# A change to a kernel

A Trainium2 kernel in raw Bass. Each change is traced through the code before it is run; then its result is given, and at the end why.

## The inputs

From the reference program:

~~~python
D_MODEL = 2048
BATCH = 1
SEQ = 256
DEPTH = 2
DEC_BATCH = 1
DEC_SEQ = 32
PAST_LEN = 256
CHUNK = 64
N_MIXERS = 2
N_LRU_LAYERS = (DEPTH + 1) // 2
N_POOL_LAYERS = DEPTH // 2
D_RNN = D_MODEL
LRU_HEADS = 8
LRU_BLOCK = D_RNN // LRU_HEADS
CONV_WIDTH = 4
LRU_C = 8.0
POOL_WINDOWS = (2, 4, 8, 16)
POOL_GROUPS = 4
POOL_GROUP_DIM = D_MODEL // POOL_GROUPS
POOL_STATE = max(POOL_WINDOWS) - 1
MOE_GROUPS = 4
MOE_EXPERTS_PER_GROUP = 4
N_EXPERTS = MOE_GROUPS * MOE_EXPERTS_PER_GROUP
MOE_TOP_K = 2
D_EXPERT = 512
DEEPNORM_ALPHA = (2.0 * DEPTH) ** 0.25
DEEPNORM_BETA = (8.0 * DEPTH) ** -0.25
LN_EPS = 1e-5
kernel_name = "hawk_pool_hmoe_stream_step"
F32 = jnp.float32
~~~

The reference program's inputs, by name, type and shape:

~~~text
x_prompt: float32 [1, 256, 2048]
x_sample: float32 [1, 32, 2048]
state_lru_h: float32 [1, 1, 2048]
state_lru_conv: float32 [1, 1, 3, 2048]
state_pool: float32 [1, 1, 15, 2048]
lru_w_in: float32 [1, 2048, 4096]
lru_conv_w: float32 [1, 4, 2048]
lru_conv_b: float32 [1, 2048]
lru_w_a: float32 [1, 8, 256, 256]
lru_b_a: float32 [1, 8, 256]
lru_w_x: float32 [1, 8, 256, 256]
lru_b_x: float32 [1, 8, 256]
lru_lambda: float32 [1, 2048]
lru_w_out: float32 [1, 2048, 2048]
pool_w: float32 [1, 4, 512, 512]
pool_scale: float32 [1, 2048]
ln_g: float32 [2, 2, 2048]
ln_b: float32 [2, 2, 2048]
moe_router_g_w: float32 [2, 2048, 4]
moe_router_g_b: float32 [2, 4]
moe_router_e_w: float32 [2, 2048, 16]
moe_router_e_b: float32 [2, 16]
moe_w_gate_up: float32 [2, 16, 2048, 1024]
moe_w_down: float32 [2, 16, 512, 2048]
~~~

## The kernel

This version passes the check below. Parts that the changes do not touch are left out, as marked.

~~~python
import numpy as np
import concourse.bass as bass
from concourse import mybir
from contextlib import ExitStack
F32 = mybir.dt.float32
F32R = mybir.dt.float32r
I32 = mybir.dt.int32
ALU = mybir.AluOpType
ACT = mybir.ActivationFunctionType
AX = mybir.AxisListType
D = 2048
KD = D // 128
TP, TS = 256, 32
T = TP + TS
TILES = [(0, 128), (128, 128), (256, 32)]
HEADS = 8
CW = 4
TG = TP + TS + CW - 1
SEAM = TP + CW - 2
UX = TG + CW - 1
NG, NE = 4, 4
FE = 512
KF = FE // 128
W = 96
ES = 64
MORE = (T - 1) // ES
FLAT = NG - 1
WINS = NG + MORE
OUTSIDE = float(1 << 20)
# ... lines 30 to 38 left out
PER_WIN = 24
C_POOL = C_MOE0 + NG * PER_WIN
C_MOE1 = C_POOL + NG
NPART, PART = 4, 1024
PARTS_CHUNK = SLOT // PART
PARTS_WIN = PER_WIN * PARTS_CHUNK
# ... lines 45 to 60 left out
PLACES_AT = 24
NV = 2 + 2 * NE
ROW_BANK = (0, 1, 2, 3, 7, 5)
# ... lines 64 to 69 stand in the diff
    return PARTS_LRU + PARTS_OUT + l * NG * PARTS_WIN
def slot_of(n):
    return (n + SLOT0) % NSLOT
# ... lines 73 to 80 left out
        self.eng, self.sem, self.n, self.i, self.per = eng, sem, 0, None, 0
# ... lines 82 to 89 left out
def encoder_step(nc, A, O):
    ctx = ExitStack()
    with ctx:
        def sb(name, shape, dt=F32):
            return ctx.enter_context(nc.sbuf_tensor(name, shape, dt))
        def sem(name):
            return ctx.enter_context(nc.semaphore(name))
        with nc.sbuf_tensor("ring_lo", [128, NSLOT, SLOT], F32R) as ring_lo:
            pass
        ring = sb("ring", [128, NSLOT, SLOT])
        xT = sb("xT", [128, KD, T])
        z = xT
        with nc.sbuf_tensor("ylo", [128, KD, T], F32R) as ylo:
            pass
        xtok = sb("xtok", [128, 3, D])
        arena = sb("arena", [128, 12 * TG])
        prmT = sb("prmT", [128, 24 * KD])
# ... lines 107 to 115 left out
        before = sb("before", [128, 128])
        iota_i = sb("iota_i", [128, 128], I32)
        iota_f = sb("iota_f", [128, 128])
# ... lines 119 to 125 stand in the diff
        cst = sb("cst", [128, KD, 8])
        cstT = sb("cstT", [128, 128])
        half_ba = sb("half_ba", [128, KD])
# ... lines 129 to 160 left out
        dst_now = sb("dst_now", [128, 2], I32)
# ... lines 162 to 168 left out
        ps = ctx.enter_context(nc.psum_tensor("ps", [128, 8, 512], F32))
        def carve(tensor, at, *shape):
            n = int(np.prod(shape))
            v = tensor[:, at:at + n]
            names = " ".join("abc"[:len(shape)])
            kw = {"abc"[i]: s for i, s in enumerate(shape[1:], 1)}
            return v.rearrange(f"p ({names}) -> p {names}", **kw) if len(shape) > 1 else v
        with nc.sbuf_tensor("work", [128, NPART * PART], F32) as work:
            pass
        whi = sb("whi", [128, NPART, PART], F32R)
        with nc.sbuf_tensor("xsel", [128, KD * NE * ES], F32) as xsel_f:
            pass
        operands = sb("operands", [128, KD * T], F32R)
        yhi = carve(operands, 0, KD, T)
        xsel = carve(xsel_f, 0, KD, NE * ES)
        up = carve(work, 0, FE)
        act = carve(work, FE, 2, KF * W)
        sel = carve(work, 1280, NE, ES)
        spread_to = carve(work, 1536, NE, W)
        slot_iota = carve(work, 1920, WINS * W)
        slot_gate = carve(work, 2688, WINS * NE)
        slot_rank = carve(work, 2720, (WINS + 1) * NE)
        slot_tok = carve(work, 2756, WINS, 2)
        slot_f = carve(work, 2772, 2, WINS)
        members = carve(work, 2788, 3, NG + NG * NE)
        rslot = carve(work, 2848, NE)
        last_block = carve(work, 3584, 512)
        Gh = members[:, :, 0:NG]
        th = carve(arena, 0, FE)
        P = carve(arena, FE, 3, WINS * W)
        XS, ZS = xtok[0:W, 0, :], xtok[0:W, 1, :]
        prow = carve(sqm, 0, 3, 128)
        xTf = xT[:, :, :].rearrange("p k t -> p (k t)")
        ln_row = [xTf[0:W, i * D:(i + 1) * D] for i in range(2)]
        res_row = [ln_row, [arena[0:W, FE:FE + D], xtok[0:W, 2, :]]]
        wg_row = arena[0:2 * KD, 0:512].rearrange("k (p g) -> k p g", g=4)
        we_row = arena[0:2 * KD, 512:2560].rearrange("k (p g) -> k p g", g=16)
        pstrow = arena[0:120, 2560:2816].rearrange("r (a p) -> r a p", a=2)
        prow_out = arena[0:PT, 0:D]
        UC, GG, GS, TR, TX, AA = [carve(arena, i * 2 * TG, 2, TG) for i in range(6)]
        TL = carve(sqm, 0, 2, TG)
        sq_last = [sqm[:, 0:T], sqm[:, T:2 * T], uext[:, 0, 0:T], uext[:, 1, 0:T]]
        sq_of = {0: [arena[:, i * T:(i + 1) * T] for i in range(KD - 4)] + sq_last, 2: sq_last * (KD // 4)}
# ... lines 212 to 219 stand in the diff
        ring_ready = [sem(f"ring_ready{i}") for i in range(NSLOT)]
        chunks_done = sem("chunks_done")
        hi_ready, lo_ready, parts_used = sem("hi_ready"), sem("lo_ready"), sem("parts_used")
# ... lines 223 to 238 left out
        z_ready = {i: sem(f"z_ready{i}") for i in (0, 2)}
# ... lines 240 to 246 left out
        x_ready = {1: sem("x_ready1")}
# ... lines 248 to 280 left out
        rows_out = [sem(f"rows_out{i}") for i in two]
        vrow = [sem(f"vrow{i}") for i in two]
        vscale = [sem(f"vscale{i}") for i in two]
# ... lines 284 to 290 stand in the diff
        out_st = sem("out_st")
        w_in = A["lru_w_in"][0].rearrange("(k p) e -> p k e", p=128)
        w_a = A["lru_w_a"].rearrange("l h i j -> (l h i j)")
        w_x = A["lru_w_x"].rearrange("l h i j -> (l h i j)")
# ... lines 295 to 301 stand in the diff
            return ring[:, slot_of(n), :]
        def xlo_block(k):
            slot, at = (SLOT0 + 2) % NSLOT if k < XLO_SPLIT else (SLOT0 + 5) % NSLOT, 1024 + (k % XLO_SPLIT) * T
# ... lines 305 to 309 left out
        def _(eng):
            xp, xs = A["x_prompt"][0], A["x_sample"][0]
            for i, (t0, m) in enumerate(TILES):
                src = xp[t0:t0 + m, :] if t0 < TP else xs
                eng.dma_start(xtok[0:m, i, :], src).then_inc(x_in[i], 16)
            def lru_slot_free(n):
                if n % 3 < 2:
                    eng.wait_ge(parts_used, NPART + (n // 3) * PARTS_HEAD + (n % 3 + 1) * PARTS_CHUNK)
                else:
                    eng.wait_ge(chunks_done, n // 3 + 1)
            for h in range(HEADS):
                for j in range(3):
                    n = 3 * h + j
                    dst = ring_at(n)
                    if n >= NSLOT:
                        lru_slot_free(n - NSLOT)
                    if j < 2:
                        col = h * 256 + (D if j == 0 else 0)
                        eng.dma_start(dst.rearrange("p (k c) -> p k c", c=256), w_in[:, :, col:col + 256])\
                           .then_inc(ring_ready[slot_of(n)], 16)
                    else:
                        for a, w in enumerate((w_a, w_x)):
                            src = w[h * (256 * 256):(h + 1) * (256 * 256)].rearrange("(k p j) -> p k j", k=2, p=128)
                            eng.dma_start(dst[:, a * 512:(a + 1) * 512].rearrange("p (k j) -> p k j", k=2), src)\
                               .then_inc(ring_ready[slot_of(n)], 16)
            for i in range(N_OUT):
                n = C_OUT + i
                if i < NSLOT:
                    lru_slot_free(n - NSLOT)
                    if i == 2:
                        eng.wait_ge(parts_used, NPART + PARTS_LRU)
                else:
                    eng.wait_ge(parts_used, NPART + PARTS_LRU + (i - NSLOT + 1) * PARTS_CHUNK)
                eng.dma_start(ring_at(n).rearrange("p (k c) -> p k c", c=256), w_out[:, :, i * 256:(i + 1) * 256])\
                   .then_inc(ring_ready[slot_of(n)], 16)
            def parts_before(l, p):
                return NPART + parts_base(l) + p * PARTS_CHUNK
            def window_loads(l, group, seq, base, first=False):
                def snap(v):
                    return v if isinstance(v, int) else eng.snap(v)
                n = base
                for kind, e in WINDOW_ORDER:
                    for c in range(CHUNKS_OF[kind]):
                        w, per_expert = (gu_w[l], D * 2 * FE) if kind == "gu" else (dn_w[l], FE * D)
                        at = snap(group * (NE * per_expert) + (e * per_expert + c * 128 * SLOT))
                        p = n - base
                        if p >= NSLOT:
                            eng.wait_ge(parts_used, snap(seq * PARTS_WIN + parts_before(l, p - NSLOT + 1)))
                        elif first and l == 1 and p >= NSLOT - NG:
                            eng.wait_ge(chunks_done, HEADS + (p - 1))
                        else:
                            last = p - NSLOT + (NG if first and l == 1 else 0)
                            eng.wait_ge(parts_used, snap(seq * PARTS_WIN + parts_before(l, last + 1)))
                        src = w[bass.ds(at, 128 * SLOT)].rearrange("(p f) -> p f", p=128)
                        dst = ring_at(n)
                        eng.dma_start(dst, src).then_inc(ring_ready[slot_of(n)], 16)
                        n += 1
            extra = 0
            for l, base in enumerate((C_MOE0, C_MOE1)):
                if l == 1:
                    for g in range(NG):
                        n = C_POOL + g
                        need = eng.snap(extra * PARTS_WIN + parts_before(1, g - NSLOT + 1))
                        eng.wait_ge(parts_used, need)
                        eng.dma_start(ring_at(n)[:, 0:2048].rearrange("p (k j) -> p k j", k=4), pool_w[g])\
                           .then_inc(ring_ready[slot_of(n)], 16)
                window_loads(l, 0, extra, base, first=True)
                for w in range(1, NG):
                    window_loads(l, w, w if l == 0 else w + extra, base)
                eng.wait_ge(route_ready[l], 1)
                n_win = eng.value_load(route_i[0:1, l, 0:1], min_val=NG, max_val=NG + MORE)
                with eng.If(n_win > NG):
                    with eng.Fori(NG, n_win) as w:
                        g = eng.value_load(route_i[0:1, l, bass.ds(w - (NG - 1), 1)], min_val=0, max_val=NG - 1)
                        window_loads(l, g, eng.snap(w + extra), base)
                with eng.Else():
                    eng.nop()
                if l == 0:
                    extra = eng.snap(n_win - NG)
                    n = base + PER_WIN - 1
# ... lines 390 to 397 stand in the diff
            eng.memset(before[:, :], 1.0).then_inc(consts, 1)
            eng.memset(ones[:, :], 1.0).then_inc(consts, 1)
            eng.memset(share[:, :], 1.0 / (32 * D)).then_inc(consts, 1)
# ... lines 401 to 407 left out
            def moe(l):
                def fetch(turn):
                    eng.wait_ge(x_out[l], 48)
                    eng.wait_ge(src_ready[l], turn)
                    eng.indirect_dma_start(xtok[:, 0, :], None, x_rows[l], bass.IndirectOffsetOnAxis(src_now[:, 0:1], 0),
                                           bounds_check=T - 1, oob_is_err=False).then_inc(rows_in[l], 16)
                def put(turn=None):
                    if turn is None:
                        eng.wait_ge(rows_last[l], 1)
                    else:
                        eng.wait_ge(x_out[l], 48)
# ... lines 419 to 425 stand in the diff
                                               bounds_check=TP - 1, oob_is_err=False).then_inc(rows_out[l], 16)
                        eng.indirect_dma_start(O["y_sample"][0], bass.IndirectOffsetOnAxis(dst_now[0:W, 1:2], 0), ZS, None,
                                               bounds_check=TS - 1, oob_is_err=False).then_inc(rows_out[l], 16)
# ... lines 429 to 438 left out
                n_win = eng.value_load(route_i[0:1, l, 0:1], min_val=NG, max_val=NG + MORE)
                with eng.Fori(FLAT + 2, n_win + 2) as turn:
# ... lines 441 to 443 left out
                return n_win
            eng.wait_ge(head_done, HEADS)
            eng.wait_ge(parts_used, NPART + PARTS_LRU)
# ... lines 447 to 449 left out
            n_win = moe(1)
            eng.wait_ge(rows_out[1], eng.snap(n_win * 32))
            eng.wait_ge(rows_in[1], eng.snap(n_win * 16 + 16))
        @block.scalar
        def _(eng):
            for l in two:
                eng.dma_start(arena[l * KD:(l + 1) * KD, 0:512],
                              A["moe_router_g_w"][l].rearrange("(k p) g -> k (p g)", p=128)).then_inc(wr_in, 16)
                eng.dma_start(arena[l * KD:(l + 1) * KD, 512:2560],
# ... lines 459 to 470 left out
            rows(V_LNG, A["ln_g"].rearrange("l j (b p) -> (l j b) p", p=128))
            rows(V_LNB, A["ln_b"].rearrange("l j (b p) -> (l j b) p", p=128))
# ... lines 473 to 475 left out
            def evacuate_x(which, to_feature, part):
                for n in part:
# ... lines 478 to 480 left out
                    t0, m = TILES[i]
# ... lines 482 to 493 left out
            def high_part(p):
# ... lines 495 to 498 left out
                eng.wait_ge(parts_used, p + 1)
# ... lines 500 to 503 left out
            for q in range(4):
                eng.activation(yhi[:, 4 * q:4 * q + 4, :], xT[:, 4 * q:4 * q + 4, :], ACT.Copy).then_inc(xs_hi, 1)
# ... lines 506 to 514 left out
            eng.activation(prmT[:, 0:336], ps[:, 7, 0:336], ACT.Copy).then_inc(init_cp, 1)
# ... lines 516 to 519 left out
            for h in range(HEADS):
                if h == 1:
# ... lines 522 to 525 left out
                    for t0, m in TILES:
                        eng.dma_start(n_rows[t0:t0 + m, :].rearrange("t (a c) -> t a c", c=256),
                                      place[0:m, 0:256].unsqueeze(1).to_broadcast([m, D // 256, 256])).then_inc(back_in, 16)
# ... lines 529 to 533 left out
                eng.wait_ge(parts_used, NPART + h * PARTS_HEAD + PARTS_CHUNK)
# ... lines 535 to 541 left out
                eng.wait_ge(parts_used, NPART + (h + 1) * PARTS_HEAD)
# ... lines 543 to 568 left out
            def squares(n, blocks):
                for k in blocks:
                    eng.wait_ge(z_ready[n], k + 1)
# ... lines 572 to 574 left out
            for p in range(NPART, PARTS_OUT):
# ... lines 576 to 585 left out
            def moe(l):
# ... lines 587 to 589 left out
                def rows(i):
                    t0, m = TILES[i]
                    evacuate_x(1 + l, False, range(4 * i, 4 * i + 4))
                    eng.wait_ge(tr_act[1 + l], 4 * i + 4)
                    eng.dma_start(x_rows[l][t0:t0 + m, :], xtok[0:m, i, :]).then_inc(x_out[l], 16)
# ... lines 595 to 601 left out
                if l == 0:
# ... lines 603 to 605 left out
                    dst = [O["lru_conv_prompt"][0, 0, k] for k in range(3)] + [O["lru_conv_sample"][0, 0, k] for k in range(3)]
                    dst += [O["lru_h_prompt"][0, 0], O["lru_h_sample"][0, 0]]
                    for j, o in enumerate(dst):
# ... lines 609 to 611 left out
                for dst, name in zip(res_row[l][l:], ("ln_g", "ln_b")[l:]):
                    eng.dma_start(dst, A[name][l, 0:1, :].to_broadcast([W, D])).then_inc(ln_row_in, 16)
                if l == 1:
                    for i, name in enumerate(("ln_g", "ln_b")):
                        eng.dma_start(ln_row[i], A[name][1, 1:2, :].to_broadcast([W, D])).then_inc(ln_row_in, 16)
                base = C_MOE0 if l == 0 else C_MOE1
                def even_rows(w, q):
                    eng.wait_ge(rows_turned[l], w * PAIRS + (q + 1))
                    for b in range(2):
                        k = 2 * q + b
# ... lines 622 to 629 stand in the diff
                    eng.wait_ge(zvar_ready[l], done)
                    eng.activation(zr[0:W, :], zr[0:W, :], ACT.Sqrt).then_inc(zstd_ready[l], 1)
                def normalise(done, done_sem):
                    if l == 0:
                        eng.wait_ge(znorm_ready[l], done)
                        eng.activation(ZS, ZS, ACT.Identity, scale=zr[0:W, :], bias=zn[0:W, :]).then_inc(done_sem, 1)
                def window(w, first=False, own=False, ahead=False):
# ... lines 637 to 647 stand in the diff
                        spread(w)
                        normalise(w, rows_ready[l])
                    eng.wait_ge(act_turned[l], w * (NE + 1) + 1)
                    eng.activation(spread_to[0:ES, :, :], ps[0:ES, 7, 0:NE * W].rearrange("p (e s) -> p e s", e=NE),
                                   ACT.Copy).then_inc(act_ready[l], 1)
                    for e in range(NE):
                        eng.wait_ge(parts_used, seq * PARTS_WIN + (parts0 + GU_END[e]))
# ... lines 655 to 657 left out
                        eng.activation(act[:, e % 2, :], ps[:, 6 + e % 2, 0:KF * W], ACT.Copy).then_inc(act_ready[l], 1)
                        if e == 0 and first and l == 1:
                            eng.wait_ge(slots_full[l], 3)
                            eng.dma_start(res_row[1][0], A["ln_g"][1, 0:1, :].to_broadcast([W, D])).then_inc(ln_row_in, 16)
# ... lines 662 to 667 left out
                    window(w, first=w == 0, ahead=w < FLAT - 1)
                eng.wait_ge(route_ready[l], 1)
                n_win = eng.value_load(route_i[0:1, l, 0:1], min_val=NG, max_val=NG + MORE)
# ... lines 671 to 678 stand in the diff
                    eng.wait_ge(znorm_ready[0], n_win)
                    for q in range(2):
                        c = slice(q * 512, (q + 1) * 512)
                        eng.activation(ZS[:, c], ZS[:, c], ACT.Identity, scale=zr[0:W, :], bias=zn[0:W, :])\
                           .then_inc(rows_last[0], 1)
                    for k in range(0, KD, 2):
                        eng.wait_ge(back_turned, k + 1)
                        g, b = (V_LNG + 1) * KD + k, (V_LNB + 1) * KD + k
                        eng.activation(xT[:, k, :], ps[:, BACK_BANK[k % 8], 0:T], ACT.Identity, scale=prmT[:, g:g + 1],
                                       bias=prmT[:, b:b + 1]).then_inc(x_ready[1], 1)
# ... lines 689 to 705 left out
        def _(eng):
            mm = nc.tensor.matmul
            eng.wait_ge(consts, 8)
            def transpose_x(which, to_feature, part=range(12)):
                for n in part:
                    i, q = n // 4, n % 4
                    t0, m = TILES[i]
# ... lines 713 to 720 left out
                    for b in range(4):
                        k = 4 * q + b
                        if to_feature:
                            last = nc.tensor.transpose(ps[:, 4 + n % 4, b * 128:b * 128 + m],
                                                       xtok[0:m, i, k * 128:(k + 1) * 128], ident[0:m, 0:m])
                        else:
                            last = nc.tensor.transpose(ps[0:m, ROW_BANK[n % 6], b * 128:(b + 1) * 128],
                                                       xT[:, k, t0:t0 + m], ident[:, :])
# ... lines 729 to 747 left out
            for h in range(HEADS):
                for j in range(2):
# ... lines 750 to 754 left out
                    for q in range(PARTS_CHUNK):
# ... lines 756 to 767 left out
                        last.then_inc(parts_used, 1)
# ... lines 769 to 815 left out
            for i in range(N_OUT):
                n = C_OUT + i
                if i >= 2:
                    eng.wait_ge(z_ready[0], 2 * (i - 1))
# ... lines 820 to 828 left out
                for q in range(PARTS_CHUNK):
# ... lines 830 to 843 left out
                    last.then_inc(parts_used, 1)
# ... lines 845 to 847 left out
            def moe(l):
# ... lines 849 to 889 left out
                def window(w, first=False, own=False, ahead=False):
                    seq = w if l == 0 else w + pe_extra[0]
# ... lines 892 to 902 left out
                    for i, (kind, e, q) in enumerate(WINDOW_PARTS):
# ... lines 904 to 907 left out
                        if first and i == OVER_AT:
                            eng.wait_ge(oh_ready[l], 2)
                            for a in range(3):
                                for j in range(a + 1):
                                    mm(ps[:, 4, a * NG:(a + 1) * NG], (before if j == a else ones)[:, :],
                                       r4[4][:, j, :], start=(j == 0), stop=(j == a))
                            for j in range(3):
                                last = mm(ps[:, 4, 3 * NG:4 * NG], ones[:, :], r4[4][:, j, :],
# ... lines 916 to 934 left out
                        if i % PARTS_CHUNK == 0:
                            eng.wait_ge(ring_ready[slot_of(n)], seq * 64 + ready_at(n))
                        if i == SLOT_GT_AT - 1:
                            eng.wait_ge(sel_ready[l], w * 2 + 2)
                        wt = ring_at(n)[:, (i % PARTS_CHUNK) * PART:(i % PARTS_CHUNK + 1) * PART]
                        if kind == "gu":
# ... lines 941 to 943 left out
                            for half in range(2):
                                last = mm(ps[half * ES:(half + 1) * ES, e % 2, :], xsel[:, k, e * ES:(e + 1) * ES],
                                          wt[:, half * 512:(half + 1) * 512], start=(k == 0), stop=(k == KD - 1),
                                          tile_position=(0, half * ES))
                        else:
# ... lines 949 to 951 left out
                            if e == 0 and q == 0:
                                if first:
# ... lines 954 to 962 stand in the diff
                                              wt[:, d * 512:(d + 1) * 512], start=start, stop=stop, tile_position=(0, rows))
                        last.then_inc(parts_used, 1)
# ... lines 965 to 967 left out
                n_win = eng.value_load(route_i[0:1, l, 0:1], min_val=NG, max_val=NG + MORE)
                with eng.Fori(FLAT, n_win) as w:
                    window(w, own=True)
                if l == 0:
                    pe_extra.append(eng.snap(n_win - NG))
                    eng.wait_ge(back_in, 96)
                    def rows_back(k):
                        for j, i in enumerate((0, 2)):
                            mm(ps[:, BACK_BANK[k % 8], j * 128:(j + 1) * 128], xtok[:, i, k * 128:(k + 1) * 128], ident[:, :],
                               start=(j == 0), stop=False)
                    for k in range(5):
                        rows_back(k)
                    eng.wait_ge(z_done[0], eng.snap(n_win * 4 + 4))
# ... lines 981 to 986 stand in the diff
                        if k in (0, 4):
                            eng.wait_ge(rows_last[0], k // 4 + 1)
                        elif k in (8, 12):
                            eng.wait_ge(z_done[0], eng.snap(n_win * 4 + (k // 4 + 3)))
                        zk, bank = xtok[:, 1, k * 128:(k + 1) * 128], BACK_BANK[k % 8]
                        mm(ps[:, bank, 0:TP], zk, place[:, 0:TP], start=False, stop=False)
                        mm(ps[:, bank, TP:T], zk, place[:, TP:T], start=False, stop=True).then_inc(back_turned, 1)
# ... lines 994 to 998 left out
            eng.wait_ge(x_ready[1], KD // 2)
            eng.wait_ge(x_odd, KD // 2)
            for g in range(NG):
# ... lines 1002 to 1004 left out
                for b in range(4):
                    last = nc.tensor.transpose(ps[0:PT, 4, b * 128:(b + 1) * 128], xT[:, 4 * g + b, T - PT:T],
                                               ident[:, :])
                last.then_inc(pst_full, 1)
# ... lines 1009 to 1017 stand in the diff
                last.then_inc(chunks_done, 1)
                if g >= 1:
                    sum_blocks(2, g - 1)
            sum_blocks(2, NG - 1)
# ... lines 1022 to 1024 left out
        def _(eng):
            V = nc.vector
            link = SelfOrder(eng, vself)
            TS_, TT_, STT = V.tensor_scalar, V.tensor_tensor, V.scalar_tensor_tensor
            def evacuate_x(which, to_feature, part=range(12)):
                for n in part:
# ... lines 1031 to 1033 left out
                    t0, m = TILES[i]
                    eng.wait_ge(tr_full[which], n + 1)
                    if to_feature:
                        o = xT[:, 4 * q:4 * q + 4, t0:t0 + m]
                        s = ps[:, 4 + n % 4, :].rearrange("p (k c) -> p k c", k=4)[:, :, 0:m]
                    else:
                        o = xtok[0:m, i, q * 512:(q + 1) * 512]
# ... lines 1041 to 1055 left out
            link(V.memset(valid[0:32, 2, :], 1.0))
            eng.wait_ge(consts, 8)
            link(V.tensor_copy(iota_f[:, :], iota_i[:, :]))
# ... lines 1059 to 1065 stand in the diff
            link(TT_(fold[:, :], fold[:, :], ident[:, 64:84], ALU.add))
            link(TT_(fold[:, :], fold[:, :], ident[:, 96:116], ALU.add))
            TS_(firstw[:, :], iota_f[:, 0:4], -1.0, 4.0, ALU.mult, ALU.add)
            link(TS_(rcount[:, :], iota_f[:, 0:16], 1.0, None, ALU.add))
# ... lines 1070 to 1080 left out
            signal(parts_used, NPART)
# ... lines 1082 to 1084 left out
            def low_part(p):
# ... lines 1086 to 1088 left out
                TT_(lo_at(n, at), ring_at(n)[:, at * PART:(at + 1) * PART],
                    whi[:, p % NPART, :].bitcast(F32), ALU.subtract).then_inc(lo_ready, 1)
            for q in range(4):
                eng.wait_ge(xs_hi, q + 1)
                for k in range(4 * q, 4 * q + 4):
                    ins = TT_(xlo_block(k), xT[:, k, :], yhi[:, k, :].bitcast(F32), ALU.subtract)
                ins.then_inc(xs_lo, 1)
                low_part(q)
            def decay_rates():
                eng.wait_ge(init_cp, 4)
                lam = prmT[:, V_LAM * KD:(V_LAM + 1) * KD]
                STT(sp[0][:, :], lam, -1.0, lam, ALU.mult, ALU.max).then_inc(derived, 1)
                TS_(half_ba[:, :], prmT[:, V_BA * KD:(V_BA + 1) * KD], 0.5, None, ALU.mult)
                TS_(half_bx[:, :], prmT[:, V_BX * KD:(V_BX + 1) * KD], 0.5, None, ALU.mult)
                eng.wait_ge(lam_exp, 1)
                link(TS_(sp[2][:, :], sp[1][:, :], 2.0, None, ALU.add))
# ... lines 1105 to 1107 left out
                link(TS_(sp[3][:, :], sp[2][:, :], 1.0 / 15, None, ALU.mult))
# ... lines 1109 to 1111 left out
                link(TS_(sp[2][:, :], lam, -1.0, 0.0, ALU.mult, ALU.max))
                link(STT(sp[3][:, :], sp[3][:, :], 2.0, sp[2][:, :], ALU.mult, ALU.add))
                TS_(c_lam[:, :], sp[3][:, :], -4.0, None, ALU.mult).then_inc(derived, 1)
                eng.wait_ge(derived, 2)
            lk = SelfOrder(eng, vlru)
            def keep_state(h):
                V.tensor_copy(cst[:, bass.ds(h * 2, 2), 6:7], TR[:, :, TP - 1:TP])
                V.tensor_copy(cst[:, bass.ds(h * 2, 2), 7:8], TR[:, :, TG - 1:TG])
# ... lines 1120 to 1129 left out
            for h in range(HEADS):
# ... lines 1131 to 1150 left out
                V.tensor_copy(cst[:, bass.ds(h * 2, 2), 3:6], uext[:, :, UX - 3:UX]).then_inc(uext_free, 1)
# ... lines 1152 to 1186 left out
            def out_add(i):
                eng.wait_ge(parts_used, NPART + PARTS_LRU + (i + 1) * PARTS_CHUNK)
                for b in range(2):
                    k = 2 * i + b
                    STT(z[:, k, :], xT[:, k, :], ALPHA, ps[:, k % 4, 0:T], ALU.mult, ALU.add).then_inc(z_ready[0], 1)
# ... lines 1192 to 1212 left out
            eng.wait_ge(z_ready[0], KD)
            eng.wait_ge(parts_used, NPART + PARTS_LRU + PARTS_OUT)
            def layer_norm(n):
# ... lines 1216 to 1220 left out
                eng.wait_ge(back_in, 48)
# ... lines 1222 to 1227 left out
                TS_(tvar, tvar, EPS * 0.5, None, ALU.max).then_inc(var_ready[n], 1)
# ... lines 1229 to 1249 left out
            def moe(l):
# ... lines 1251 to 1296 left out
                def overflow():
# ... lines 1298 to 1303 left out
                    link(TS_(block[:, :, :], slot[:, :, :], float(ES), None, ALU.is_ge))
                    for m in range(1, MORE):
                        link(STT(more[:, :], n_g[:, :], float(m * ES), more[:, :], ALU.is_gt, ALU.add))
                        if m > 1:
                            link(STT(block[:, :, :], slot[:, :, :], float(m * ES), block[:, :, :], ALU.is_ge, ALU.add))
                    link(STT(slot[:, :, :], block[:, :, :], -float(ES), slot[:, :, :], ALU.mult, ALU.add))
                    link(V.memset(mbase[:, :], 0.0))
                    for g in range(1, NG):
# ... lines 1312 to 1314 left out
                    link(STT(first[:, :, :], first[:, :, :], float(NG), block[:, :, :], ALU.add, ALU.add))
                    link(TS_(slot[:, :, :], slot[:, :, :], 1.0, None, ALU.add))
                    link(STT(first[:, :, :], first[:, :, :], float(W), slot[:, :, :], ALU.mult, ALU.add))
# ... lines 1318 to 1323 left out
                def one_hot(w0, w1):
                    for i in range(3):
                        iota = iota_f[:, 0:W] if w1 == 1 else slot_iota[:, w0 * W:w1 * W]
                        ins = TS_(P[:, i, w0 * W:w1 * W], iota, slotno[:, i, :], None, ALU.is_equal)
# ... lines 1328 to 1338 left out
                def more_windows():
                    link(V.memset(route_f[:, :], 0.0))
                    link(V.tensor_reduce(route_f[:, 0:1], more[:, :], AX.X, ALU.add))
                    link(TS_(route_f[:, 0:1], route_f[:, 0:1], float(NG), None, ALU.add))
                    link(TT_(more[:, :], more[:, :], mbase[:, :], ALU.add))
                def route(x):
                    link(TS_(t4[:, :], mbase[:, :], float(x), None, ALU.is_le))
                    link(TT_(t4[:, :], t4[:, :], gidx[:, :], ALU.mult))
                    link(STT(t4[:, :], more[:, :], float(x), t4[:, :], ALU.is_gt, ALU.mult))
# ... lines 1348 to 1352 left out
                def places():
                    tk, held = slot_tok[0:W, :, 0], slot_tok[0:W, :, 1]
                    f = [slot_f[0:W, i, :] for i in range(2)]
                    link(V.tensor_copy(slot_tok[0:W, :, :], placed[:, :, 0:2]))
                    link(TS_(f[0], held, -OUTSIDE, OUTSIDE, ALU.mult, ALU.add))
# ... lines 1358 to 1365 stand in the diff
                        link(TS_(f[1], tk, float(TP), -OUTSIDE, ALU.is_ge, ALU.mult))
                        link(STT(f[0], f[0], OUTSIDE, tk, ALU.mult, ALU.add))
                        link(TT_(f[1], f[1], tk, ALU.add))
                        link(TS_(f[0], f[0], OUTSIDE, None, ALU.add))
                        link(TS_(f[1], f[1], OUTSIDE - TP, None, ALU.add))
                        link(V.tensor_copy(slot_dst[0:W, :, :], slot_f[0:W, :, :]))
                def fetch_from(w):
                    V.tensor_copy(src_now[0:W, :], slot_src[0:W, bass.ds(w, 1)]).then_inc(src_ready[l], 1)
                def put_to(done):
                    for i in range(1 + l):
                        ins = V.tensor_copy(dst_now[0:W, i:i + 1], slot_dst[0:W, i, bass.ds(done - 1, 1)])
                    ins.then_inc(dst_ready[l], 1)
                def odd_rows(w, q):
                    eng.wait_ge(rows_turned[l], w * PAIRS + (q + 1))
                    for b in range(2):
                        k = 2 * q + b
                        ins = TS_(xsel[:, k, :], ps[:, 7, b * 256:(b + 1) * 256], affine_of[:, l, 0, k:k + 1],
                                  affine_of[:, l, 1, k:k + 1], ALU.mult, ALU.add)
                    ins.then_inc(xsel_odd[l], 1)
                def choose(lk, ranks):
                    lk(TS_(rslot[0:W, :], ranks, -1.0, None, ALU.add))
                    TT_(sel[0:W, :, :], iota_f[0:W, 0:ES].unsqueeze(1).to_broadcast([W, NE, ES]),
                        rslot[0:W, :].unsqueeze(2).to_broadcast([W, NE, ES]), ALU.is_equal).then_inc(sel_ready[l], 1)
                def add_rows(b, done):
                    zb = ZS[:, b * 512:(b + 1) * 512]
# ... lines 1391 to 1393 left out
                def row_stats(done, b):
                    eng.wait_ge(z_done[l], done * 4 + (b + 1))
                    V.bn_stats(zstat[0:W, b, :], ZS[:, b * 512:(b + 1) * 512]).then_inc(vrow[l], 1)
                def row_var(done):
# ... lines 1398 to 1401 left out
                    TS_(zr[0:W, :], zmv[0:W, 1:2], EPS, None, ALU.add).then_inc(zvar_ready[l], 1)
# ... lines 1403 to 1408 left out
                def row_affine(h):
                    c = slice(h * 1024, (h + 1) * 1024)
                    STT(ZS[:, c], ZS[:, c], zmv[0:W, 0:1], ln_row[0][:, c], ALU.subtract, ALU.mult).then_inc(vaff[l], 1)
                def row_finish(done, h, done_sem):
                    c = slice(h * 1024, (h + 1) * 1024)
                    eng.wait_ge(vaff[l], done * 2 + (h + 1))
                    ins = STT(ZS[:, c], ZS[:, c], zr[0:W, :], ln_row[1][:, c], ALU.mult, ALU.add)
                    if h == 1:
                        ins.then_inc(done_sem, 1)
                def window(w, first=False, own=False, ahead=False):
                    seq = w if l == 0 else w + dve_extra[0]
                    lk = SelfOrder(eng, vmoe[l])
                    lk.start(w, MOE_LINKS)
                    if first:
                        eng.wait_ge(slots_full[l], 2)
                        lk(TS_(gslot[0:W, :], ps[0:W, 5, 16:16 + NE], 0.5, None, ALU.mult))
                    else:
                        eng.wait_ge(vgate[l], 1)
                        lk(V.tensor_copy(gslot[0:W, :], slot_gate[0:W, bass.ds(w * NE, NE)]))
# ... lines 1428 to 1433 left out
                    if first:
                        overflow()
                        if l == 0:
                            for a in range(WINS):
                                ins = TS_(slot_iota[:, a * W:(a + 1) * W], iota_f[:, 0:W], float(a * W), None, ALU.add)
                            link(ins)
                        one_hot(1, WINS)
                    else:
# ... lines 1442 to 1449 stand in the diff
                        row_var(w)
                        put_to(w)
# ... lines 1452 to 1457 left out
                    for e in range(NE):
# ... lines 1459 to 1461 left out
                        if e == 0:
                            if first:
                                eng.wait_ge(slots_full[l], 3)
                                link(TS_(slot_gate[0:W, :].rearrange("p (w e) -> p w e", e=NE), placed[:, :, 2 + NE:NV], 0.5,
# ... lines 1466 to 1475 left out
                        if e == 1:
# ... lines 1477 to 1479 left out
                            lk(STT(ZS, XS, ALPHA, res_row[l][0], ALU.mult, ALU.mult))
                            STT(ZS, res_row[l][1], ALPHA, ZS, ALU.mult, ALU.add).then_inc(kept[l], 1)
                        if e == 0:
                            eng.wait_ge(act_turned[l], w * (NE + 1) + 1)
                            choose(lk, slot_rank[0:W, bass.ds((w + 1) * NE, NE)])
# ... lines 1485 to 1492 left out
                link(TS_(zn[0:W, :], ps[0:W, 5, 1:2], -OUTSIDE, OUTSIDE, ALU.mult, ALU.add))
# ... lines 1494 to 1501 left out
                n_win = eng.value_load(route_i[0:1, l, 0:1], min_val=NG, max_val=NG + MORE)
                with eng.Fori(FLAT, n_win) as w:
                    window(w, own=True)
                extra = 0 if l == 0 else dve_extra[0]
                eng.wait_ge(kept[l], eng.snap(n_win + 1))
                if l == 0:
                    eng.wait_ge(back_in, 48)
                    V.memset(place[W:128, 0:TP], 0.0)
                    V.tensor_copy(place[W:128, TP:T], ident[W:128, W:128])
                    for t0, m in TILES:
                        TS_(place[0:W, t0:t0 + m], iota_f[0:W, 0:m], float(t0), slot_f[0:W, 0, bass.ds(n_win - 1, 1)],
                            ALU.add, ALU.is_equal)
# ... lines 1514 to 1521 stand in the diff
                row_scale(n_win)
                if l == 1:
                    for h in range(2):
                        row_affine(h)
                    for h in range(2):
                        row_finish(n_win, h, rows_last[l])
                else:
                    eng.wait_ge(znorm_ready[0], n_win)
                    for q in range(2, 4):
                        c = slice(q * 512, (q + 1) * 512)
                        TS_(ZS[:, c], ZS[:, c], zr[0:W, :], zn[0:W, :], ALU.mult, ALU.add).then_inc(z_done[0], 1)
                    dve_extra.append(eng.snap(n_win - NG))
            def pool_add(g):
                eng.wait_ge(pst_full, g + 1)
                link(TS_(z[:, 4 * g:4 * g + 4, :], xT[:, 4 * g:4 * g + 4, :], ALPHA, None, ALU.mult))
                eng.wait_ge(chunks_done, HEADS + g + 1)
                for b in range(4):
                    k = 4 * g + b
                    c = V_SCALE * KD + k
                    STT(z[:, k, :], ps[:, b, 0:T], prmT[:, c:c + 1], z[:, k, :], ALU.mult, ALU.add)\
                        .then_inc(z_ready[2], 1)
# ... lines 1543 to 1556 stand in the diff
                V.tensor_copy(pext[:, :, PW:Ls], xT[:, blk, 0:TP])
                V.tensor_copy(pext[:, :, Ls:Ls + PW], poolpre[:, :, blk].rearrange("p r k -> p k r"))
                link(V.tensor_copy(pext[:, :, Ls + PW:PX], xT[:, blk, TP:T]))
                src = pext
                for j in range(g + 1):
                    step = 1 << j
                    lo = 2 * step - 1
                    dst = (pa, pb)[j % 2]
                    link(TT_(dst[:, :, lo:PX], src[:, :, lo:PX], src[:, :, lo - step:PX - step], ALU.add))
                    src = dst
                if g >= 2:
                    eng.wait_ge(z_ready[2], 4 * (g - 1))
                pd = pdiff[g % 2]
                STT(pd[:, :, 0:TP], src[:, :, PW:Ls], 1.0 / win, xT[:, blk, 0:TP], ALU.mult, ALU.subtract)
                link(STT(pd[:, :, TP:T], src[:, :, Ls + PW:PX], 1.0 / win, xT[:, blk, TP:T], ALU.mult, ALU.subtract))
                rc = rcount[:, 0:win - 1].unsqueeze(1).to_broadcast([128, 4, win - 1])
                link(TT_(src[:, :, PW:PW + win - 1], src[:, :, PW:PW + win - 1], rc, ALU.mult))
# ... lines 1574 to 1581 stand in the diff
_INS = ["x_prompt", "x_sample", "state_lru_h", "state_lru_conv", "state_pool", "lru_w_in", "lru_conv_w", "lru_conv_b",
        "lru_w_a", "lru_b_a", "lru_w_x", "lru_b_x", "lru_lambda", "lru_w_out", "pool_w", "pool_scale", "ln_g", "ln_b",
        "moe_router_g_w", "moe_router_g_b", "moe_router_e_w", "moe_router_e_b", "moe_w_gate_up", "moe_w_down"]
_OUTS = [("y_prompt", (1, TP, D)), ("y_sample", (1, TS, D)), ("lru_h_prompt", (1, 1, D)),
         ("lru_conv_prompt", (1, 1, CW - 1, D)), ("pool_prompt", (1, 1, PW, D)), ("lru_h_sample", (1, 1, D)),
         ("lru_conv_sample", (1, 1, CW - 1, D)), ("pool_sample", (1, 1, PW, D))]
def kernel(**inputs):
# ... lines 1589 to 1592 left out
    A = {name: nc.dram_tensor(f"in_{name}", arrays[f"in_{name}"].shape, F32, kind="ExternalInput").ap() for name in _INS}
    O = {name: nc.dram_tensor(f"out_{name}", shape, F32, kind="ExternalOutput").ap() for name, shape in _OUTS}
# ... lines 1595 to 1597 left out
~~~

## The check

Each version is built for the chip and then run in the instruction-level simulator with its race detector on. The run must end, and the outputs must be finite and agree with the reference within bounds. A version can fail by a data race, a semaphore race, a deadlock, NaN or inf, wrong values, a read of memory that it has not written, or a refusal by the build. The simulator fills memory that was never written with NaN and refuses most reads of bytes that still belong to an earlier tile. The race detector takes semaphore waits and drains, with what follows from them, as order. Queue order serves between TensorE's matmuls and transposes, except in the row-tile case below; on another engine it does not order a compute instruction's write after an earlier compute instruction's read, whatever the distance. It also counts as data races, when nothing orders them, two engines on one PSUM bank and 32-partition quadrant, reads included; two matmuls from different row tiles of one tiling mode into one bank and quadrant; and two Pool instructions in which different Q7 cores both read or both write the same 16 partitions, the cores being counted from each operand's start partition. A wait on an engine's compute instruction covers its earlier compute instructions. Most reads of SBUF or PSUM bytes last written under another tensor's name are refused, padding included.

## Change 1, to the kernel above

~~~diff
--- before.py
+++ after.py
@@ -64,6 +64,8 @@
 BACK_BANK = (0, 1, 5, 6, 7, 2, 3, 4)
 QB = 32
 LAST_OF_BANK = (2, 0, 1)
+LAST_CHUNK = {4: (0, (2, 3)), 5: (1, (2, 3)), 6: (2, (2,)), 7: (2, (3,))}
+BANK_LEFT = (3, 2, 0)
 OUT_STEP = (16, 32)
 V_CW, V_CB, V_BA, V_BX, V_LAM, V_LNG, V_LNB, V_SCALE, V_H0, V_CONV0 = 0, 4, 5, 6, 7, 8, 12, 16, 17, 18
 def parts_base(l):
@@ -119,7 +121,6 @@
         tok_i = sb("tok_i", [128, 3], I32)
         vals = sb("vals", [128, 3, NV])
         tok, rank_vals, gate_vals = vals[:, :, 0:2], vals[:, :, 2:2 + NE], vals[:, :, 2 + NE:NV]
-        dump = sb("dump", [128, 1])
         valid = sb("valid", [128, 3, 1])
         rcount = sb("rcount", [128, 16])
         poolpre = sb("poolpre", [128, PW, KD])
@@ -212,8 +213,8 @@
         xtf = xtok[:, :, :].rearrange("p i d -> p (i d)")
         yT = carve(xtf, 0, KD, T)
         PX = PW + TP + PW + TS
-        pext, pa, pb = [carve(xtf, i * 4 * PX, 4, PX) for i in range(3)]
-        pdiff = [carve(xtf, 12 * PX + i * 4 * T, 4, T) for i in range(2)]
+        pext, pa, pb = [carve(xsel_f, i * 4 * PX, 4, PX) for i in range(3)]
+        pdiff = [carve(work, 0, 4, T), carve(arena, D, 4, T)]
         x_in = [sem(f"x_in{i}") for i in range(3)]
         prm_in, wr_in, pst_in, brow_in = sem("prm_in"), sem("wr_in"), sem("pst_in"), sem("brow_in")
         consts = sem("consts")
@@ -284,7 +285,7 @@
         vaff = [sem(f"vaff{i}") for i in two]
         vgate = [sem(f"vgate{i}") for i in two]
         ln_row_in = sem("ln_row_in")
-        back_in, back_turned, x_odd = sem("back_in"), sem("back_turned"), sem("x_odd")
+        back_in, back_late, back_turned, x_odd = sem("back_in"), sem("back_late"), sem("back_turned"), sem("x_odd")
         cst_done, cstT_full, cstT_ready = sem("cst_done"), sem("cstT_full"), sem("cstT_ready")
         pst_full, pst_copied = sem("pst_full"), sem("pst_copied")
         pool_diff = sem("pool_diff")
@@ -295,7 +296,7 @@
         w_out = A["lru_w_out"][0].rearrange("(k p) e -> p k e", p=128)
         pool_w = A["pool_w"][0].rearrange("g (k p) j -> g p k j", p=128)
         x_rows = [nc.dram_tensor(f"x_rows{l}", (T, D), F32).ap() for l in two]
-        n_rows = nc.dram_tensor("n_rows", (T + W, D), F32).ap()
+        n_rows = nc.dram_tensor("n_rows", (T, D), F32).ap()
         gu_w = [A["moe_w_gate_up"][l].rearrange("e d f -> (e d f)") for l in two]
         dn_w = [A["moe_w_down"][l].rearrange("e f d -> (e f d)") for l in two]
         def ring_at(n):
@@ -390,8 +391,9 @@
                     eng.wait_ge(ring_ready[slot_of(n)], eng.snap(n_win * 64 + (ready_at(n) - 64)))
                     eng.wait_ge(rows_in[0], eng.snap(n_win * 16 + 16))
                     eng.wait_ge(back_in, 48)
-                    for dst, (t0, m) in zip((xtok[:, 0, :], xtok[:, 2, :], xtok[W:128, 1, :]), TILES):
-                        eng.dma_start(dst, n_rows[t0:t0 + m, :]).then_inc(back_in, 16)
+                    for c, landed in ((slice(0, D // 2), back_in), (slice(D // 2, D), back_late)):
+                        for dst, (t0, m) in zip((xtok[:, 0, c], xtok[:, 2, c], xtok[W:128, 1, c]), TILES):
+                            eng.dma_start(dst, n_rows[t0:t0 + m, c]).then_inc(landed, 16)
         @block.gpsimd
         def _(eng):
             eng.memset(ident[:, :], 0.0).then_inc(consts, 1)
@@ -419,7 +421,8 @@
                         eng.wait_ge(dst_ready[l], turn)
                         eng.wait_ge(rows_ready[l], turn)
                     if l == 0:
-                        eng.indirect_dma_start(n_rows, bass.IndirectOffsetOnAxis(dst_now[0:W, 0:1], 0), ZS, None)\
+                        eng.indirect_dma_start(n_rows, bass.IndirectOffsetOnAxis(dst_now[0:W, 0:1], 0), ZS, None,
+                                               bounds_check=T - 1, oob_is_err=False)\
                            .then_inc(rows_out[l], 16)
                     else:
                         eng.indirect_dma_start(O["y_prompt"][0], bass.IndirectOffsetOnAxis(dst_now[0:W, 0:1], 0), ZS, None,
@@ -622,8 +625,9 @@
                         last = eng.activation(xsel[:, k, :], ps[:, 6, b * 256:(b + 1) * 256], ACT.Identity,
                                               scale=affine_of[:, l, 0, k:k + 1], bias=affine_of[:, l, 1, k:k + 1])
                     last.then_inc(xsel_even[l], 1)
-                def take_last():
+                def take_last(used):
                     for r, c in enumerate(LAST_OF_BANK):
+                        eng.wait_ge(parts_used, used - BANK_LEFT[r])
                         last = eng.activation(last_block[c * QB:(c + 1) * QB, :], ps[3 * QB:4 * QB, 2 + r, :], ACT.Copy)
                     last.then_inc(last_ready[l], 1)
                 def spread(done):
@@ -637,11 +641,10 @@
                     seq = w if l == 0 else w + act_extra[0]
                     parts0 = parts_base(l) + NPART
                     if not first:
-                        eng.wait_ge(parts_used, seq * PARTS_WIN + parts0)
                         if own:
                             even_rows(w, 0)
                             even_rows(w, 2)
-                        take_last()
+                        take_last(seq * PARTS_WIN + parts0)
                         if own:
                             even_rows(w, 4)
                             even_rows(w, 6)
@@ -671,8 +674,7 @@
                 with eng.Fori(FLAT, n_win) as w:
                     window(w, own=True)
                 extra = 0 if l == 0 else act_extra[0]
-                eng.wait_ge(parts_used, eng.snap((n_win + extra) * PARTS_WIN + (parts_base(l) + NPART)))
-                take_last()
+                take_last((n_win + extra) * PARTS_WIN + (parts_base(l) + NPART))
                 spread(n_win)
                 if l == 0:
                     act_extra.append(eng.snap(n_win - NG))
@@ -954,9 +956,13 @@
                                     eng.wait_ge(vgate[l], 2)
                                 else:
                                     eng.wait_ge(z_done[l], w * 4 + 4)
-                            wt = ring_at(n)[:, (f % 2) * D:(f % 2 + 1) * D]
-                            start, stop = e == 0 and f == 0, e == NE - 1 and f == KF - 1
-                            for r in ((0, 1), (2,))[q % 2]:
+                            if e == NE - 1 and q in LAST_CHUNK:
+                                products = [(LAST_CHUNK[q][0], k) for k in LAST_CHUNK[q][1]]
+                            else:
+                                products = [(r, f) for r in ((0, 1), (2,))[q % 2]]
+                            for r, f in products:
+                                wt = ring_at(n)[:, (f % 2) * D:(f % 2 + 1) * D]
+                                start, stop = e == 0 and f == 0, e == NE - 1 and f == KF - 1
                                 c = LAST_OF_BANK[r]
                                 for rows, slots0, d in ((0, 0, r), (QB, QB, r), (2 * QB, 2 * QB, r), (3 * QB, c * QB, 3)):
                                     last = mm(ps[rows:rows + QB, 2 + r, :], act[:, e % 2, f * W + slots0:f * W + slots0 + QB],
@@ -981,6 +987,8 @@
                     for k in range(5, 8):
                         rows_back(k)
                     for k in range(KD):
+                        if k == 8:
+                            eng.wait_ge(back_late, 48)
                         if k >= 8:
                             eng.wait_ge(x_ready[1] if k % 2 == 0 else x_odd, k // 2 - 3)
                             rows_back(k)
@@ -1009,9 +1017,9 @@
                 eng.wait_ge(pool_diff, g + 1)
                 eng.wait_ge(ring_ready[slot_of(n)], pe_extra[0] * 64 + ready_at(n))
                 wv = ring_at(n)[:, 0:2048].rearrange("p (k j) -> p k j", k=4)
-                if g >= 1:
-                    eng.wait_ge(z_ready[2], 4 * g)
                 for b in range(4):
+                    if g >= 1:
+                        eng.wait_ge(z_ready[2], 4 * (g - 1) + b + 1)
                     for k in range(4):
                         last = mm(ps[:, b, 0:T], wv[:, k, b * 128:(b + 1) * 128], pdiff[g % 2][:, k, :],
                                   start=(k == 0), stop=(k == 3))
@@ -1059,7 +1067,6 @@
             V.memset(src_now[:, :], 1 << 20)
             V.memset(tok[:, :, 1:2], 1.0)
             link(V.tensor_copy(tok[:, :, 0], tok_i[:, :]))
-            TS_(dump[:, :], tok[:, 0, 0:1], float(T), None, ALU.add)
             V.memset(slot_src[:, WINS:WINS + 1], 1 << 20)
             V.tensor_copy(gidx[:, :], iota_f[:, 0:4])
             link(TT_(fold[:, :], ident[:, 0:20], ident[:, 32:52], ALU.add))
@@ -1358,8 +1365,6 @@
                     link(TT_(f[0], f[0], tk, ALU.add))
                     link(V.tensor_copy(slot_src[0:W, 0:WINS], f[0]))
                     if l == 0:
-                        link(TS_(f[0], held, -1.0, 1.0, ALU.mult, ALU.add))
-                        link(STT(f[0], f[0], dump[0:W, :], tk, ALU.mult, ALU.add))
                         link(V.tensor_copy(slot_dst[0:W, 0, :], f[0]))
                     else:
                         link(STT(f[0], tk, float(TP), held, ALU.is_ge, ALU.subtract))
@@ -1442,8 +1447,8 @@
                         fetch_from(w + 1)
                         eng.wait_ge(kept[l], w + 1)
                         for b in range(4):
-                            if b % 2 == 0:
-                                eng.wait_ge(parts_used, seq * PARTS_WIN + (parts_base(l) + NPART + (-1 if b == 0 else 0)))
+                            if b < 3:
+                                eng.wait_ge(parts_used, seq * PARTS_WIN + (parts_base(l) + NPART - BANK_LEFT[b]))
                             add_rows(b, w)
                         for b in range(4):
                             row_stats(w, b)
@@ -1514,8 +1519,8 @@
                 else:
                     put_to(n_win)
                 for b in range(4):
-                    if b % 2 == 0:
-                        eng.wait_ge(parts_used, eng.snap((n_win + extra) * PARTS_WIN + (parts_base(l) + NPART - (b == 0))))
+                    if b < 3:
+                        eng.wait_ge(parts_used, eng.snap((n_win + extra) * PARTS_WIN + (parts_base(l) + NPART - BANK_LEFT[b])))
                     add_rows(b, n_win)
                     row_stats(n_win, b)
                 row_var(n_win)
@@ -1543,14 +1548,8 @@
             dve_extra = []
             layer_norm(0)
             moe(0)
-            for k in range(1, KD, 2):
-                eng.wait_ge(back_turned, k + 1)
-                g, b = (V_LNG + 1) * KD + k, (V_LNB + 1) * KD + k
-                TS_(xT[:, k, :], ps[:, BACK_BANK[k % 8], 0:T], prmT[:, g:g + 1], prmT[:, b:b + 1], ALU.mult, ALU.add).then_inc(x_odd, 1)
-            eng.wait_ge(x_ready[1], KD // 2)
-            eng.wait_ge(x_odd, KD // 2)
             Ls = PW + TP
-            for g in range(NG):
+            def pool_prepare(g):
                 win = 2 << g
                 blk = slice(4 * g, 4 * g + 4)
                 V.memset(pext[:, :, 0:PW], 0.0)
@@ -1574,8 +1573,19 @@
                 TT_(pd[:, :, 0:win - 1], src[:, :, PW:PW + win - 1], xT[:, blk, 0:win - 1], ALU.subtract)\
                     .then_inc(pool_diff, 1)
                 eng.wait_ge(pool_diff, g + 1)
-                if g >= 1:
-                    pool_add(g - 1)
+            for k in range(1, KD, 2):
+                eng.wait_ge(back_turned, k + 1)
+                g, b = (V_LNG + 1) * KD + k, (V_LNB + 1) * KD + k
+                TS_(xT[:, k, :], ps[:, BACK_BANK[k % 8], 0:T], prmT[:, g:g + 1], prmT[:, b:b + 1], ALU.mult, ALU.add).then_inc(x_odd, 1)
+                if k == 3:
+                    eng.wait_ge(x_ready[1], 2)
+                    eng.wait_ge(x_odd, 2)
+                    pool_prepare(0)
+            eng.wait_ge(x_ready[1], KD // 2)
+            eng.wait_ge(x_odd, KD // 2)
+            for g in range(1, NG):
+                pool_prepare(g)
+                pool_add(g - 1)
             pool_add(NG - 1)
             layer_norm(2)
             moe(1)
~~~

### Trace

1. Hunks in order.
 - `LAST_CHUNK`, `BANK_LEFT`: constants for the down-projection order and for waits on `parts_used`.
 - `dump` goes, with its `TS_` and its use in `places`.
 - `pext, pa, pb` move from `xtok` to `xsel_f`; `pdiff` moves to `work` at 0 and `arena` at D.
 - New semaphore `back_late`; `n_rows` shrinks from T+W to T rows; the sync reload is split into column halves.
 - The scatter into `n_rows` gains `bounds_check=T - 1, oob_is_err=False`.
 - `take_last(used)` waits per bank; the two whole-window waits go.
 - TensorE reorders the last expert's down products over banks 2 to 4.
 - `rows_back` for k>=8 waits on `back_late`; the pool matmul waits per block on `z_ready[2]`.
 - Vector: per-bank waits before `add_rows`; `pool_prepare(0)` moves into the odd-block loop after k=3.

2. LAST_CHUNK. Down parts per expert: KF=4 slices f and q in 0..7, so q = 2f for banks (0,1) and 2f+1 for bank (2). For e=3 the parts q=0..3 keep f=0,1 in all three banks. q=4 gives bank r=0 with f=2,3; q=5 gives r=1 with f=2,3; q=6 gives (2,2); q=7 gives (2,3). Every (r,f) occurs once. Stop falls at f=3, the last in each bank; start is e==0 and f==0, untouched.
 Is f=3's weight present at q=4? A chunk is SLOT wide, and the weight slice is `(f % 2) * D:(f % 2 + 1) * D`, so one SLOT of 2D=4096 holds two f slices and PARTS_CHUNK = 4096/1024 = 4. Thus q=4..7 share one chunk, f=2 and 3, and its ring wait occurs at `i % PARTS_CHUNK == 0`, on q=4. The `n` is that chunk's for all four. This closes. Is `act` for f=3 ready? The slice is `act[:, e % 2, f * W...]`, and the activation copies all KF*W columns at once, so the expert's wait covers it.

3. BANK_LEFT = (3,2,0). Bank 2 (r=0) is finished after q=4, when three parts remain (5,6,7); bank 3 after q=5, two remain; bank 4 after q=7, none remain. Does the window end with expert 3's down part q=7? The removed Vector code used `-1 if b == 0`, waiting for one short of the end for banks 0 and 1, which fits a window ending with q=7 of expert 3 in the old order (q=6 being the last (0,1) part). So the count -1 agrees. Completion order: MATMULs complete in program order, so `parts_used >= used-3` means bank 2 is done.
 Do other increments reach `parts_used` out of order? Only TensorE after the initial NPART by Vector's `signal`. Monotone from one engine.

4. PSUM collisions between early readers and the matmuls. Does TensorE still write bank 2 when ScalarE reads `ps[96:128, 2]` after used-3? The remaining parts q=5..7 write banks 3 and 4 only. ScalarE reading bank 3 after used-2: the remaining parts write bank 4. Vector versus ScalarE: `take_last` reads quadrant 96..127 of banks 2..4; `add_rows(b)` body is omitted, but it uses `ZS` rows 0..W=96, three quadrants of bank 2+b for b<3, and for b=3 `last_block`. Different quadrants, so no clash. The next window's overwrite: the down start for e=0,q=0 waits `z_done >= w*4+4`, after `add_rows` for all four, and `add_rows(3)` must depend on `last_ready`, which follows the last `take_last` read. ScalarE's increment sits on the last activation and covers earlier ones. Closed by those waits.
 In `take_last`, does ScalarE overwrite `last_block` too early, now starting three parts before the end? Earlier `last_block` readers are the prior window's `add_rows(3)`. Those precede `z_done = w*4`, which TensorE required before beginning this window's downs. The chain runs through `parts_used`. First `take_last` at w=1 has no prior reader in this layer. `last_block` lies at work 3584..4096, whose low-part users of the LRU phase ended long before.

5. `take_last` after the loop: the argument is `(n_win + extra) * PARTS_WIN + ...`, then `used - BANK_LEFT[r]` goes to `wait_ge` unsnapped. In the passing code the same kind of expression was wrapped in `eng.snap`; inside `window` an expression `seq * PARTS_WIN + parts0` went straight to `wait_ge`. Expressions are lowered to register operations, and plain `w * 4 + 4` waits occur too. For l=1 `(n_win + extra)` with both register values resembles `seq = w + act_extra[0]`, used unsnapped. Legal.

6. Scatter to `n_rows`. Slots that hold no token formerly went to dump rows from T up. Now `slot_dst` copies f[0], the same value as `slot_src`: `f[0] = held*(-OUTSIDE)+OUTSIDE + tk`. Empty slots get 2^20 + 0; held get tk. Exact in fp32. `bounds_check=T - 1` drops index > 287, as in `fetch`. Does the place matrix read `slot_f[0:W, 0, ...]` after the loops? It does: `TS_(place, iota, t0, slot_f[0:W, 0, bass.ds(n_win-1,1)], add, is_equal)`. Formerly an empty slot had T+p, which matches no column 0..287; now 2^20, also none. Closed.
 Were all T rows of `n_rows` initialised? ScalarE fills them with `n_rows[t0:t0+m]` from `place` over TILES, 48 of `back_in`, covering 288 rows. Yes.
 `rows_out` increments are 16 per DMA irrespective of dropped rows.

7. Reload. `back_in` 48+48=96: three DMAs of the first half. `back_late` 48: three of the second. TensorE's `back_in >= 96` covers columns 0..1023, k=0..7; k>=8 columns start at 1024, after `back_late`. Semaphore race on `back_in`: the first 48 is awaited by sync before issuing the next, so 96 implies all. Row `xtok[W:128,1]` is read with `zk` for k<8, first half; k>=8 after the `back_late` wait at k==8. Column split is legal: last dim contiguous 1024 elements.

8. Pool buffers. `pext` was in `xtok`, which moved because `rows_back` still reads `xtok` while `pool_prepare(0)` runs. PX = 15+256+15+32 = 318; 4*PX = 1272, three take 3816. `xsel_f` has 16*4*64 = 4096 floats. Fits. But `xsel_f` is a tensor whose with-block ended before `operands` was entered: `with nc.sbuf_tensor("xsel", ...) as xsel_f: pass`, then `operands` of KD*T=4608 floats at the same address. Reads under the name xsel of bytes written under xsel are fine; pext, pa, pb are written before being read? pext: columns 0..PW memset, PW..Ls copy, Ls..Ls+PW, Ls+PW..PX: all written. pa: written from lo=1; level 1 reads pa from lo-step = 3-2 = 1. Level 2: lo=7, step 4, reads pb from 3, written from 3. Level 3: lo=15, step 8, reads pa from 7. Good. Is the low end padded? `src[:, :, PW:...]`, PW=15, fine.
 Who last reads `xsel` of layer 0? TensorE gate-up matmuls; Vector passed the last `parts_used` wait, covering them. ScalarE's `even_rows` writes precede those matmuls. Closed; the next write of `xsel` by ScalarE in layer 1 follows `layer_norm(2)`, and TensorE's `yhi` bytes were earlier.

9. `pdiff[0]` = work 0..1152: overlaps `up` (0..512) and `act` (512..512+2*384=1280). Who uses these last? ScalarE writes `act`, TensorE reads it; Vector waited on all parts. `up` likely Vector/ScalarE writes before act. Fine. `pdiff[1]` = arena 2048..3200. P spans FE=512 to 512+3*WINS*W: MORE = 287//64 = 4, WINS=8, 3*768=2304, ending 2816. P's readers are TensorE selections of layer 0, all before the parts. `res_row[0]` is `ln_row` in xTf; `res_row[1][0]` is arena 512..2560, layer 1's DMA, which on ScalarE waits `slots_full[1] >= 3`, long after the pool matmuls. `slot_iota` (work 1920 up), filled only for l=0, lies above 1152, so layer 1 keeps it. `prow_out` is arena 0..2048 and ends exactly where `pdiff[1]` starts.

10. Correction to step 4: the removed whole-window wait also stood before `even_rows(w, 0)`. Can ScalarE now overwrite `xsel` while window w-1 still multiplies from it? `even_rows` waits `rows_turned >= w*PAIRS + q + 1`, a TensorE increment. For an own window TensorE makes it inside `window(w)`, after window w-1's parts; matmuls complete in order. For ahead windows the code is partly left out, but no removed wait stands between it and the printed lines. Bank 6 is likewise read only after its turn.

11. `pool_prepare(0)` early. It waits `x_ready[1] >= 2` (k=0,2) and `x_odd >= 2` (k=1,3), which are blocks 0..3, exactly `blk`. Deadlock? TensorE needs `x_odd >= 1` at k=9 and 2 at k=11, both already given; k=13 needs 3, given after the preparation. `pool_prepare(0)` has no TensorE wait (`g >= 2` only). Its final `eng.wait_ge(pool_diff, 1)` meets its own increment, and orders `pext` reuse by g=1. TensorE reads `pdiff[0]` after `pool_diff >= 1` and after both readiness waits for all KD blocks, which frees banks 0..3.

12. Pool matmul waits: block b of g waits `4*(g-1)+b+1`; g=1,b=0 needs 1, the STT that read bank 0; g=3,b=3 needs 12. Vector reads bank b only after `chunks_done`, covering the whole group. `pdiff` reuse at g=2 waits z_ready 4, after group 0's matmuls.

13. Weighing. The riskiest access is the early read of banks 2 and 3 while TensorE continues; the rearranged last chunk writes only later banks and closes it. The moved pool buffers close on sizes and on earlier part waits. The unseen lines are the body of `add_rows`, the ahead windows and the semaphore total (one more). The forecast is a pass.

Verdict before the run: it passes the check (chance of passing: 80 in 100).

### Result

The version passed the check. It also gave the right result on a Trainium2 chip.

## Why change 1 passed

A near version failed with a semaphore race:

~~~text
SemaphoreRace: PE (I-7131) waits for semaphore $239 back_in >= 96, which can be met by SP (I-556) (incremented it to 64), SP (I-557) (incremented it to 80), SP (I-558) (incremented it to 96) and also by SP (I-559) (incremented it to 112), SP (I-560) (incremented it to 128), SP (I-561) (incremented it to 144): on hardware the wait may pass after either.
~~~

From that version to this one:

~~~diff
--- before.py
+++ after.py
@@ -286,5 +286,5 @@
         vgate = [sem(f"vgate{i}") for i in two]
         ln_row_in = sem("ln_row_in")
-        back_in, back_turned, x_odd = sem("back_in"), sem("back_turned"), sem("x_odd")
+        back_in, back_late, back_turned, x_odd = sem("back_in"), sem("back_late"), sem("back_turned"), sem("x_odd")
         cst_done, cstT_full, cstT_ready = sem("cst_done"), sem("cstT_full"), sem("cstT_ready")
         pst_full, pst_copied = sem("pst_full"), sem("pst_copied")
@@ -392,7 +392,7 @@
                     eng.wait_ge(rows_in[0], eng.snap(n_win * 16 + 16))
                     eng.wait_ge(back_in, 48)
-                    for c in (slice(0, D // 2), slice(D // 2, D)):
+                    for c, landed in ((slice(0, D // 2), back_in), (slice(D // 2, D), back_late)):
                         for dst, (t0, m) in zip((xtok[:, 0, c], xtok[:, 2, c], xtok[W:128, 1, c]), TILES):
-                            eng.dma_start(dst, n_rows[t0:t0 + m, c]).then_inc(back_in, 16)
+                            eng.dma_start(dst, n_rows[t0:t0 + m, c]).then_inc(landed, 16)
         @block.gpsimd
         def _(eng):
@@ -989,5 +989,5 @@
                     for k in range(KD):
                         if k == 8:
-                            eng.wait_ge(back_in, 144)
+                            eng.wait_ge(back_late, 48)
                         if k >= 8:
                             eng.wait_ge(x_ready[1] if k % 2 == 0 else x_odd, k // 2 - 3)
~~~

The place most easily broken is the split reload of `n_rows` into `xtok`. Sync now issues six DMAs: three for columns 0 to 1023, three for columns 1024 to 2047. The first three raise `back_in` from 48 to 96; the last three raise `back_late` to 48. TensorE waits `back_in` >= 96 before `rows_back(0)`, and at `k == 8`, where the columns start at 1024, `eng.wait_ge(back_late, 48)`. Each wait then needs the full increment of every DMA counted on its semaphore so far.

In the near version all six raised `back_in`. Its message names the pair: TensorE's wait for 96 can be met by SP I-556 to I-558 (64, 80, 96) and also by I-559 to I-561 (112, 128, 144). Nothing orders the two halves' completions, so 96 could be reached with second-half DMAs while a first-half one is still landing, and the matmuls would read stale `xtok`.

The deciding rule is in the Trainium skill's DMA page: completion is not FIFO per issuing engine, and DMAs in flight that share a semaphore can fill one another's count. The earlier 48 on `back_in` is safe because sync waits for it before issuing any reload. The passing version also gave the right result on a chip.

The trace in hindsight. The forecast was right. Step 7 decided it: `back_in` takes 48+48=96 from the first half, and `back_late` carries the second half to 48. One clause of step 9 is too strong: the readers of `P` are not all before the parts. Vector calls `one_hot(1, WINS)` after `overflow()`, and TensorE makes the overflow counts inside its loop over the parts, at `i == OVER_AT`, so the reads for later windows fall among the first window's parts. The conclusion stands, since Vector waits for all of layer 0's parts before it writes `pdiff[1]`. Steps 2, 4, 9 and 10 lean on left-out lines: the `act` wait before the down parts, the body of `add_rows`, users of `up`, and the ahead windows. Step 3 took the window's ending from the removed wait, since `WINDOW_PARTS` is not printed. The pass settles these for the simulated inputs, with no race reported there. Step 13 ranked the early bank reads as riskiest, whereas the near version's run shows that the reload's semaphore was the place that broke.

To carry over. When one DMA reload is split into parts that are awaited separately while all are in flight, check that each separately awaited part has its own semaphore, because a partial count on a shared one does not say which DMAs have landed.
